# A change to a kernel

A Trainium2 kernel in raw Bass. Each change is traced through the code before it is run; then its result is given, and at the end why.

## The inputs

From the reference program:

~~~python
D_MODEL = 1024
BATCH = 1
SEQ = 256
DEPTH = 2
N_A_LAYERS = DEPTH // 2
N_B_LAYERS = DEPTH - N_A_LAYERS
EPS = 1e-6
HG_EXPAND = 128
HG_HEADS = D_MODEL // HG_EXPAND
HG_DK = D_MODEL // HG_HEADS
HG_DV = D_MODEL // HG_HEADS
HG_CHUNK = 64
DIL_GROUPS = ((128, 1), (512, 4), (2048, 16))
N_GROUPS = len(DIL_GROUPS)
HEAD_DIM = 128
KV_PER_GROUP = 2
Q_PER_KV = 2
Q_WIDTH = N_GROUPS * KV_PER_GROUP * Q_PER_KV * HEAD_DIM
KV_WIDTH = N_GROUPS * KV_PER_GROUP * HEAD_DIM
ATT_OUT_WIDTH = KV_PER_GROUP * Q_PER_KV * HEAD_DIM
ROT_DIM = HEAD_DIM // 4
ROPE_THETA = 500000.0
Q_BLOCK = 128
PEER_HEADS = 8
PEER_TOPK = 16
N_KEYS = 128
N_EXPERTS = N_KEYS * N_KEYS
PEER_DKEY = 256
PEER_CHUNK = 128
kernel_name = "yoco_hgrn2_dilated_attn_peer"
_drawn_inputs = setup_inputs
def setup_inputs(seed: int = 0) -> dict:
    key = jax.random.key(seed)
    ks = jax.random.split(key, 20)
    nrm = jax.random.normal
    D = D_MODEL
    return {
        "x": nrm(ks[0], (BATCH, SEQ, D), jnp.float32),
        "hgrn_norm": 1.0 + 0.02 * nrm(ks[1], (N_A_LAYERS, D), jnp.float32),
        "hgrn_w_in": nrm(ks[2], (N_A_LAYERS, D, 4 * D), jnp.float32) * D ** -0.5,
        "hgrn_lb_logits": 0.1 * nrm(ks[3], (N_A_LAYERS + 1, D), jnp.float32),
        "hgrn_out_norm": 1.0 + 0.02 * nrm(ks[4], (N_A_LAYERS, HG_DV), jnp.float32),
        "hgrn_w_out": nrm(ks[5], (N_A_LAYERS, D, D), jnp.float32) * D ** -0.5,
        "kv_norm": 1.0 + 0.02 * nrm(ks[6], (D,), jnp.float32),
        "w_kv": nrm(ks[7], (D, 2 * KV_WIDTH), jnp.float32) * D ** -0.5,
        "k_norm": 1.0 + 0.02 * nrm(ks[8], (HEAD_DIM,), jnp.float32),
        "attn_norm": 1.0 + 0.02 * nrm(ks[9], (N_B_LAYERS, D), jnp.float32),
        "w_q": nrm(ks[10], (N_B_LAYERS, D, Q_WIDTH), jnp.float32) * D ** -0.5,
        "q_norm": 1.0 + 0.02 * nrm(ks[11], (N_B_LAYERS, HEAD_DIM), jnp.float32),
        "w_o": nrm(ks[12], (N_B_LAYERS, ATT_OUT_WIDTH, D), jnp.float32) * ATT_OUT_WIDTH ** -0.5,
        "ffn_norm": 1.0 + 0.02 * nrm(ks[13], (DEPTH, D), jnp.float32),
        "peer_w_q": nrm(ks[14], (DEPTH, D, PEER_HEADS * PEER_DKEY), jnp.float32) * D ** -0.5,
        "peer_sub_keys": nrm(ks[15], (DEPTH, 2, N_KEYS, PEER_DKEY // 2), jnp.float32) * (PEER_DKEY // 2) ** -0.5,
        "peer_u": nrm(ks[16], (DEPTH, N_EXPERTS, D), jnp.float32) * D ** -0.5,
        "peer_v": nrm(ks[17], (DEPTH, N_EXPERTS, D), jnp.float32) * PEER_HEADS ** -0.5,
    }
def setup_inputs(seed=0):
    import zlib
    import numpy as np
    out = dict(_drawn_inputs(seed))
    spreads = {}
    factors = {'kv_norm': 5.058, 'k_norm': 6.104, 'attn_norm': 7.297, 'q_norm': 6.089}
    for name, (base, spread) in spreads.items():
        noise = np.random.default_rng([zlib.crc32(name.encode()), seed]).standard_normal(out[name].shape)
        drawn = base * np.exp(spread * noise) if base else spread * noise
        out[name] = __import__('jax').numpy.asarray(drawn.astype(out[name].dtype))
    for name, factor in factors.items():
        out[name] = (out[name] * factor).astype(out[name].dtype)
    return out
~~~

## The kernel

This version passes the check below. Parts that the changes do not touch are left out, as marked.

~~~python
import concourse.bass as bass
from concourse import mybir
from contextlib import ExitStack
F32 = mybir.dt.float32
U32 = mybir.dt.uint32
U8 = mybir.dt.uint8
ALU = mybir.AluOpType
ACT = mybir.ActivationFunctionType
AX = mybir.AxisListType
P = 128
D = 1024
KT_D = D // P
TILES = 2
# ... lines 14 to 19 stand in the diff
NKH = N_GROUPS * KV_PER_GROUP
NJH = KV_PER_GROUP * Q_PER_KV
HALF_ROT = HD // 8
HEADS = 8
TOPK = 16
PART = 2
PARTS = ((0, 1), (1, 1), (2, 2), (4, 2), (6, 2))
N_KEYS = 128
N_EXPERTS = N_KEYS * N_KEYS
PHASES = 4
RING = 8
GROUPS = TOPK // RING
ROUNDS = HEADS * GROUPS
SLOTS = HEADS * TOPK
WRING = 4
CHUNK = 2048
LAST_ROWS = 2
GELU_CUBE = 0.044715
GELU_SCALE = 0.7978845608028654
# ... lines 39 to 44 stand in the diff
LENT_FIRST = W_KV + W_P1 - W_P0 - LENT
GAIN_ROWS = 5
ROW_HG, ROW_KV, ROW_ATT, ROW_F0, ROW_F1 = range(GAIN_ROWS)
GAIN_HG = GAIN_KV = 0
# ... lines 49 to 56 left out
class Chain:
    def __init__(self, engine, sem):
        self.engine, self.sem, self.n, self.base, self.step = engine, sem, 0, 0, None
    def tick(self, ins):
        self.n += 1
        ins.then_inc(self.sem, 1)
    def link(self, ins):
        self.tick(ins)
        self.engine.wait_ge(self.sem, self.base + self.n if self.step is None else self.step + (self.base + self.n))
    def enter(self, i, per):
        self.base, self.n, self.per, self.step = self.base + self.n, 0, per, i * per
# ... lines 68 to 73 stand in the diff
        self.banks = 0
        self.transposes = 0
        self.normed = 0
        self.pairs = 0
        self.met = {}
    def next(self, name, n=1):
        self.met[name] = self.met.get(name, 0) + n
        return self.met[name]
def build(nc, x_d, wall_d, gains_d, lb_d, headg_d, rope_d, amask_d, lmask_d, ident_d, iota_d, skt_d,
          u_d, v_d, out_d):
    ctx = ExitStack()
    with ctx:
        def sb(name, shape, dt=F32):
            return ctx.enter_context(nc.sbuf_tensor(name, shape, dt))
        def sem(name):
            return ctx.enter_context(nc.semaphore(name))
        u_ring = sb("u_ring", [P, RING, D])
        v_ring = sb("v_ring", [P, RING, D])
# ... lines 92 to 95 left out
        xp = sb("xp", [P, TILES, D])
        xn = sb("xn", [P, D])
        xT = sb("xT", [P, KT_D, P])
        gains = sb("gains", [P, 3, D])
        headg = sb("headg", [P, 3, HD])
# ... lines 101 to 104 left out
        lmask = sb("lmask", [P, LEVELS + 1, P], U8)
        ident = sb("ident", [P, P])
# ... lines 107 to 110 left out
        gate_all = sb("gate_all", [P, PHASES * SLOTS])
# ... lines 112 to 114 left out
        qT, kT, bT, eT, qe, ke, vi, gi, on, sT, raw, state = (part(n * D, D) for n in range(12))
# ... lines 116 to 127 left out
        ms = sb("ms", [P, 16])
        rs = sb("rs", [P, 16])
# ... lines 130 to 154 left out
        def pb(name, width):
            return ctx.enter_context(nc.psum_tensor(name, [P, width], F32))
        acc = pb("acc", D)
        bank = [pb("bank0", 512), pb("bank1", 512)]
        tr = pb("tr", D)
        scp = pb("scp", D)
        x_in = sem("x_in")
        consts_in = sem("consts_in")
        later_in = sem("later_in")
        late_in = sem("late_in")
        gain_in = sem("gain_in")
        w_in = [sem(f"w_in{r}") for r in range(WRING)]
        lent_in = [sem("lent_in_u"), sem("lent_in_v")]
        w_used = sem("w_used")
        bank_read = sem("bank_read")
        u_in = [sem(f"u_in{r}") for r in range(RING)]
        v_in = [sem(f"v_in{r}") for r in range(RING)]
        u_used = sem("u_used")
        v_used = sem("v_used")
        pool_tick = sem("pool_tick")
# ... lines 175 to 185 left out
        to_transpose = sem("to_transpose")
# ... lines 187 to 189 left out
        value = sem("value")
        projected = sem("projected")
# ... lines 192 to 203 left out
        PHASE_OF = [(0, 0), (0, 1), (1, 0), (1, 1)]
# ... lines 205 to 229 left out
        def _(sp):
# ... lines 231 to 233 left out
            for dst, src in (gain(GAIN_HG, ROW_HG), (ident[:, :], ident_d), (lbl[:, :, :], lb_d)):
                sp.dma_start(dst, src).then_inc(consts_in, 16)
            sp.sem_inc(w_used, WRING)
            at = 0
            def stream(at, first, count, lent=0):
                whole = count // WRING
                with sp.Fori(0, whole) as i:
                    for j in range(WRING):
                        sp.wait_ge(w_used, i * WRING + (at + j + 1 - lent))
                        sp.dma_start(w_ring[:, (at + j) % WRING, :],
                                     wall_d[bass.ds(i * WRING + (first + j), 1), :, :].rearrange("o p n -> p (o n)"))\
                          .then_inc(w_in[(at + j) % WRING], 16)
                for j in range(whole * WRING, count):
                    sp.wait_ge(w_used, at + j + 1 - lent)
                    sp.dma_start(w_ring[:, (at + j) % WRING, :], wall_d[first + j]).then_inc(w_in[(at + j) % WRING], 16)
                return at + count
            at = stream(at, W_IN, WRING)
            for dst, src in ((on, lmask_d), (headg[:, :, :], headg_d), gain(GAIN_F0, ROW_F0), (skt[:, :, :, :], skt_d),
                             (iota[:, :], iota_d), (h[:, 1, :], x_d[1]), gain(GAIN_ATT, ROW_ATT)):
                sp.dma_start(dst, src).then_inc(later_in, 16)
            at = stream(at, WRING, W_OUT - WRING)
            for n in range(LENT // 2):
                sp.dma_start(lent[n], wall_d[W_P1 - LENT + n]).then_inc(lent_in[0], 16)
            at = stream(at, W_OUT, W_KV - W_OUT)
            for n in range(LENT // 2, LENT):
                sp.dma_start(lent[n], wall_d[W_P1 - LENT + n]).then_inc(lent_in[1], 16)
            assert at == LENT_FIRST
            at += LENT
            at = stream(at, W_IN, WRING, LENT)
            at = stream(at, WRING, W_KV - WRING)
            at = stream(at, W_P0, W_P1 - W_P0)
            sp.wait_ge(mixed, TILES)
            for dst, src in ((amask, amask_d), gain(GAIN_KV, ROW_KV), (rope[:, :, :, :], rope_d)):
                sp.dma_start(dst, src).then_inc(late_in, 16)
            for t in range(TILES):
                at = stream(at, W_KV, W_P0 - W_KV)
                if t == 0:
                    sp.wait_ge(acc_read, 1)
                    dst, src = gain(GAIN_F1, ROW_F1)
                    sp.dma_start(dst, src).then_inc(gain_in, 16)
                at = stream(at, W_P1, W_END - W_P1)
            sp.wait_ge(acc_read, PHASES - 1)
            sp.dma_start(out_d[0], h[:, 0, :]).then_inc(stored, 16)
            for c in range(2):
                s = slice(c * 512, (c + 1) * 512)
                sp.wait_ge(acc_read, PHASES + c)
                sp.dma_start(out_d[1, :, s], h[:, 1, s]).then_inc(stored, 16)
            sp.wait_ge(stored, 16 * 3)
        @block.gpsimd
        def _(pool):
            nc.gpsimd.memset(qe, 0.0).then_inc(cleared, 1)
            nc.gpsimd.memset(sT, 0.0).then_inc(cleared, 1)
            pool.sem_inc(v_used, 1)
            with pool.Fori(0, PHASES * HEADS) as i:
                pool.wait_ge(idx_ready, i + 1)
                for g in range(GROUPS):
                    pool.wait_ge(v_used, i * TOPK + (g * RING + 1))
                    nc.gpsimd.tensor_copy(idx_cur[:, g * RING:(g + 1) * RING],
                                          idx_all[:, bass.ds(i * TOPK + g * RING, RING)]).then_inc(idx_set, 1)
                    pool.wait_ge(idx_set, i * GROUPS + (g + 1))
                    for ring, table, arrived, used, credit in ((u_ring, u_d, u_in, u_used, 0),
                                                               (v_ring, v_d, v_in, v_used, 1)):
                        for r in range(RING):
                            pool.wait_ge(used, i * TOPK + (g * RING + r + 1 + credit))
                            pool.sem_inc(pool_tick, 1)
                            nc.gpsimd.indirect_dma_start(
                                out=ring[:, r, :], out_offset=None, in_=table,
                                in_offset=bass.IndirectOffsetOnAxis(ap=idx_cur[:, g * RING + r:g * RING + r + 1], axis=0))\
                                .then_inc(arrived[r], 16)
        @block.vector
        def _(dve):
# ... lines 305 to 307 left out
            link, tick = chain.link, chain.tick
            count = Count()
            def tt(out, a, b, op):
                return V.tensor_tensor(out, a, b, op)
            def wait_next(sem, n=1):
                dve.wait_ge(sem, count.next(sem.name, n))
            def over(ap, n):
                return ap.unsqueeze(2).to_broadcast([P, ap.shape[1], n])
            def rsqrt(n, count_of):
                y, m, t = rs[:, 0:n], ms[:, 0:n], rt[:, 0:n]
                link(V.tensor_scalar(m, m, 1.0 / count_of, EPS, ALU.mult, ALU.add))
                link(V.tensor_scalar(t.bitcast(U32), m.bitcast(U32), 1, None, ALU.logical_shift_right))
                tick(V.tensor_scalar(y.bitcast(U32), t.bitcast(U32), -1.0, RSQRT_SEED, ALU.mult, ALU.add))
                link(V.tensor_scalar(m, m, -0.5, None, ALU.mult))
                for _ in range(3):
                    if n == 1:
                        link(V.scalar_tensor_tensor(out=t, in0=y, scalar=m, in1=y, op0=ALU.mult, op1=ALU.mult))
                    else:
                        link(tt(t, y, y, ALU.mult))
                        link(tt(t, t, m, ALU.mult))
                    link(V.scalar_tensor_tensor(out=y, in0=t, scalar=1.5, in1=y, op0=ALU.add, op1=ALU.mult))
# ... lines 329 to 332 left out
            def head_rsqrt(src, n):
                link(V.tensor_reduce(ms[:, 0:n], src.rearrange("p (n e) -> p n e", n=n), AX.X, ALU.add))
                rsqrt(n, HD)
            def scale_gain(t, gain, dst, scale):
# ... lines 337 to 340 left out
                dve.sem_inc(to_transpose, 1)
            def ask():
                dve.sem_inc(argument, 1)
            def answer():
                wait_next(value)
# ... lines 346 to 349 left out
            def gate_by(x, th):
                link(V.scalar_tensor_tensor(out=x, in0=th, scalar=1.0, in1=x, op0=ALU.add, op1=ALU.mult))
            def heads_of(a, n=HG_HEADS):
                return a.rearrange("p (n e) -> p n e", n=n)
# ... lines 354 to 363 left out
            def hgrn(t):
# ... lines 365 to 375 left out
                wait_next(projected)
# ... lines 377 to 403 left out
                wait_next(projected)
                gate_by(qT, ke)
                dve.sem_inc(operands, 1)
                for level in range(LEVELS + 1):
                    if level < LEVELS:
                        answer()
                        q_dst, k_dst = level_buffers[(level + 1) % 2]
                        tick(decay(level + 1, 1, q_dst, qT))
                        link(decay(level + 1, 0, k_dst, kT))
                        dve.sem_inc(operands, 1)
                        if level + 2 <= LEVELS:
                            exponents(level + 2)
                    if level % 2 == 0:
                        yield
# ... lines 418 to 425 stand in the diff
                        link(tt(heads_of(eT), b3[:, :, P - 1:P].to_broadcast([P, HG_HEADS, P]), b3, ALU.subtract))
                        ask()
                        answer()
                        link(tt(ke, kT, eT, ALU.mult))
                        dve.sem_inc(to_transpose, 1)
                        count.transposes += 1
                if t > 0:
                    ask()
# ... lines 434 to 452 stand in the diff
            def rotate(x, n, t):
                x3 = heads_of(x, n)
                x1, x2 = x3[:, :, 0:HALF_ROT], x3[:, :, HALF_ROT:2 * HALF_ROT]
                cos, sin = (rope[:, t, m:m + 1, :].to_broadcast([P, n, HALF_ROT]) for m in range(2))
                tick(tt(rp[:, 0, 0:n, :], x1, cos, ALU.mult))
                tick(tt(rp[:, 1, 0:n, :], x2, sin, ALU.mult))
                tick(tt(rp[:, 2, 0:n, :], x2, cos, ALU.mult))
                link(tt(rp[:, 3, 0:n, :], x1, sin, ALU.mult))
                tick(tt(x1, rp[:, 0, 0:n, :], rp[:, 1, 0:n, :], ALU.subtract))
# ... lines 462 to 467 left out
            def attention(t):
# ... lines 469 to 478 left out
                wait_next(projected)
                norm_heads(ks, NKH, 1)
                rotate(ks, NKH, t)
                dve.sem_inc(to_transpose, 1)
                count.transposes += 1
                yield
                wait_next(projected)
                norm_heads(qs, NQH, 2)
                rotate(qs, NQH, t)
                dve.sem_inc(to_transpose, 1)
# ... lines 489 to 510 left out
                dve.sem_inc(to_transpose, 1)
# ... lines 512 to 518 left out
            def key_part(p):
                lo, heads = PARTS[p]
                if p < 3:
                    wait_next(projected)
# ... lines 523 to 535 left out
            def pair_part(phase, p):
                layer, t = PHASE_OF[phase]
                lo, heads = PARTS[p]
# ... lines 539 to 544 left out
                g3 = gate_all[:, phase * SLOTS + lo * TOPK:phase * SLOTS + (lo + heads) * TOPK]\
# ... lines 546 to 552 left out
                link(tt(hot_n, over(abf[:, 0:heads, :, :].rearrange("p n a k -> p (n a k)"), TOPK),
                        iota[:, :].unsqueeze(1).to_broadcast([P, 2 * heads * TOPK, TOPK]), ALU.is_equal))
                h4 = hot_n.rearrange("p (m k) n -> p m k n", k=TOPK)
                link(tt(h4, h4, tif[:, 0:heads, :, :].rearrange("p n a k -> p (n a) k").unsqueeze(2)
                        .to_broadcast([P, 2 * heads, TOPK, TOPK]), ALU.mult))
                link(V.tensor_reduce(ef[:, 0:heads, :, :].rearrange("p n a k -> p (n a k)"), hot_n, AX.X, ALU.add))
                link(V.scalar_tensor_tensor(out=en[:, 0:heads, :], in0=ef[:, 0:heads, 0, :], scalar=float(N_KEYS),
                                            in1=ef[:, 0:heads, 1, :],
                                            op0=ALU.mult, op1=ALU.add))
# ... lines 562 to 567 stand in the diff
                link(V.scalar_tensor_tensor(out=g3, in0=g3, scalar=0.5, in1=over(gsum[:, 0:heads], TOPK), op0=ALU.mult,
                                            op1=ALU.mult))
            def route(phase):
# ... lines 571 to 582 stand in the diff
                    count.transposes += 1
                    dve.sem_inc(to_transpose, 1)
                count.normed = count.transposes
                dve.sem_inc(mixed, 1)
                token_rsqrt(t)
                link(V.tensor_copy(xr[:, t:t + 1], rs[:, 0:1]))
                dve.sem_inc(factor_ready, 1)
                yield
                dve.wait_ge(transposed, count.normed)
                link(V.tensor_scalar(xp[:, t, :], xp[:, t, :], xr[:, t:t + 1], None, ALU.mult))
                count.chunks += 8
                count.banks += 10
# ... lines 595 to 608 stand in the diff
                return (attention if layer else hgrn)(t)
            def gather(phase, lo, hi):
                layer, t = PHASE_OF[phase]
                first = phase * ROUNDS + lo
                def round_of(i, n):
                    at = lambda per, value: value if i is None else i * (GROUPS * per) + value
                    g = (lo + n) % GROUPS
                    c = slice(g * RING, (g + 1) * RING)
                    for r in range(RING):
                        dve.wait_ge(u_in[r], at(16, 16 * (first + n + 1)))
                        V.scalar_tensor_tensor(out=u_ring[:, r, :], in0=u_ring[:, r, :], scalar=1.0, in1=xp[:, t, :],
                                               op0=ALU.mult, op1=ALU.mult,
                                               accum_out=z[:, g * RING + r:g * RING + r + 1]).then_inc(u_used, 1)
                    dve.wait_ge(u_used, at(RING, RING + (first + n + 1) * RING))
                    gate = (first + n) * RING
                    gate = gate_all[:, gate:gate + RING] if i is None else gate_all[:, bass.ds(i * (GROUPS * RING) + gate, RING)]
# ... lines 625 to 629 left out
                    dve.wait_ge(ez_ready, at(1, first + n + 1))
# ... lines 631 to 646 left out
                elif hi == ROUNDS:
# ... lines 648 to 651 left out
                    dve.wait_ge(v_in[r0], 16 * PHASES * ROUNDS)
                    link(V.tensor_scalar(last, last, weight(r0), None, ALU.mult))
                    for r in range(r0 + 1, RING):
                        dve.wait_ge(v_in[r], 16 * PHASES * ROUNDS)
# ... lines 656 to 667 left out
        def _(act):
# ... lines 669 to 672 left out
            def wait_next(sem, n=1):
                act.wait_ge(sem, count.next(sem.name, n))
            def give(out, in_, func, **more):
                wait_next(argument)
                link(A.activation(out, in_, func, **more))
                act.sem_inc(value, 1)
            def take_transposes(*copies):
                count.transposes += 1
                act.wait_ge(transposed, count.transposes)
                for n, (dst, src) in enumerate(copies):
                    (link if n == len(copies) - 1 else tick)(A.activation(dst, src, ACT.Copy))
                act.sem_inc(transposes_read, 1)
            def take_width(dst):
                take_transposes(*((dst[:, 4 * c:4 * c + 4, :].rearrange("p n t -> p (n t)"), tr[:, c * 512:(c + 1) * 512])
                                  for c in range(2)))
            def take_bank(chunks, *moves):
                count.chunks += chunks
                act.wait_ge(w_used, WRING + count.chunks)
# ... lines 691 to 696 left out
            def hgrn(t):
                def take_half(c, *moves):
                    s = slice(c * 512, (c + 1) * 512)
                    take_bank(2, *((dst[:, s], 0, 512, func, scale) for dst, func, scale in moves))
                tanh_of = lambda dst: (dst, ACT.Tanh, 0.5)
# ... lines 702 to 705 left out
                act.sem_inc(projected, 1)
# ... lines 707 to 709 left out
                give(eT, eT, ACT.Exp)
                take_half(1, (qT, ACT.Copy, 0.5), tanh_of(ke))
                act.sem_inc(projected, 1)
                take_half(0, (vi, ACT.Copy, 1.0))
                yield
                for level in range(2, LEVELS + 1):
                    give(eT, eT, ACT.Exp)
                    if level == 4:
                        take_half(1, (vi, ACT.Copy, 1.0))
# ... lines 719 to 745 stand in the diff
                take_bank(2, (ks[:, 0:512], 0, 512, ACT.Copy, 1.0))
                yield
                take_bank(2, (ks[:, 512:768], 0, 256, ACT.Copy, 1.0), (val[:, t, 0:256], 256, 256, ACT.Copy, 1.0))
                take_bank(2, (val[:, t, 256:768], 0, 512, ACT.Copy, 1.0))
                act.sem_inc(projected, 1)
                yield
                take_width(xT)
                take_bank(2, (qs[:, 0:512], 0, 512, ACT.Copy, 1.0))
# ... lines 754 to 758 left out
                act.sem_inc(projected, 1)
# ... lines 760 to 766 left out
                for j in range(NJH):
                    wait_next(argument)
                    link(A.activation(pr[:, 0:3 * nk], pr[:, 0:3 * nk], ACT.Exp, bias=nmx[:, j:j + 1],
                                      accum_out=den[:, j:j + 1]))
                    act.sem_inc(probs_ready, 1)
                    blocks = [(0, min(4, nb))] + ([(4, nb)] if nb > 4 else [])
# ... lines 773 to 779 left out
            def route_part(phase, p):
                lo, heads = PARTS[p]
# ... lines 782 to 788 left out
            def route(phase):
                layer, t = PHASE_OF[phase]
                def queries(c):
                    take_bank(2, (qpT[:, 4 * c:4 * c + 4, :].rearrange("p n t -> p (n t)"), 0, 512, ACT.Copy, 1.0))
                def scores(c):
                    wait_next(scored)
                    act.wait_ge(factor_ready, phase + 1)
                    link(A.activation(s_all[:, 2 * c:2 * c + 2, :, :].rearrange("p n a k -> p (n a k)"),
                                      bank[count.banks % 2][:, :], ACT.Copy, scale=xr[:, t:t + 1]))
                    act.sem_inc(bank_read, 1)
                    count.banks += 1
                def head(n):
                    take_bank(1, (qpT[:, 2 * n:2 * n + 2, :].rearrange("p n t -> p (n t)"), 0, 256, ACT.Copy, 1.0))
                    wait_next(scored)
                    act.wait_ge(factor_ready, phase + 1)
                    link(A.activation(s_all[:, n, :, :].rearrange("p a k -> p (a k)"),
                                      bank[count.banks % 2][:, 0:256], ACT.Copy, scale=xr[:, t:t + 1]))
# ... lines 806 to 813 stand in the diff
                route_part(phase, 0)
                queries(1)
                queries(2)
                scores(1)
# ... lines 818 to 822 left out
                act.sem_inc(projected, 1)
                yield rest(phase)
            def mixer(phase):
                layer, t = PHASE_OF[phase]
                return (attention if layer else hgrn)(t)
            def gather(phase, lo, hi):
                first = phase * ROUNDS + lo
                def round_of(i, n):
                    at = lambda per, value: value if i is None else i * (GROUPS * per) + value
                    g = (lo + n) % GROUPS
                    c = slice(g * RING, (g + 1) * RING)
                    act.wait_ge(zi_ready, at(1, first + n + 1))
                    A.activation(ez[:, c], zi[:, c], ACT.Tanh, scale=GELU_SCALE).then_inc(ez_ready, 1)
                    act.wait_ge(act_ready, at(1, first + n + 1))
                    for r in range(rows_for_pe(phase, lo + n)):
                        act.wait_ge(v_used, at(RING, (first + n) * RING + r + 2))
                        A.activation(diag[:, r, :], ident[:, :], ACT.Copy,
                                     scale=act_w[:, g * RING + r:g * RING + r + 1]).then_inc(diag_ready, 1)
# ... lines 841 to 851 left out
        def _(pe):
            M = nc.tensor.matmul
            count = Count()
            def wait_next(sem, n=1):
                pe.wait_ge(sem, count.next(sem.name, n))
            def transpose(blocks):
                if count.transposes:
                    pe.wait_ge(transposes_read, count.transposes)
                if count.pairs:
                    pe.wait_ge(pair_read, count.pairs)
                for n, src in enumerate(blocks):
                    ins = nc.tensor.transpose(tr[:, n * P:(n + 1) * P], src, ident[:, :])
                ins.then_inc(transposed, 1)
                count.transposes += 1
# ... lines 866 to 878 stand in the diff
                return [a[:, n * P:(n + 1) * P] for n in range(KT_D)]
            def take_turn():
                if count.banks >= 2:
                    pe.wait_ge(bank_read, count.banks - 1)
                count.banks += 1
                return bank[(count.banks - 1) % 2]
            def next_chunk():
                n = count.chunks
                count.chunks += 1
                if LENT_FIRST <= n < LENT_FIRST + LENT:
                    pe.wait_ge(lent_in[2 * (n - LENT_FIRST) // LENT], 16 * (LENT // 2))
# ... lines 890 to 900 stand in the diff
                                for k in range(KT_D):
                                    ins = M(out[:, (2 * c + b) * P:(2 * c + b + 1) * P], w[:, k, b * P:(b + 1) * P],
                                            xT[:, k, :], start=k == 0, stop=k == KT_D - 1)
                        else:
                            for k in range(KT_D):
                                ins = M(out[:, c * 256:(c + 1) * 256], xT[:, k, :], w[:, k, :], start=k == 0,
                                        stop=k == KT_D - 1)
                        ins.then_inc(w_used, 1)
            def hgrn(t):
                def scores(level):
                    wait_next(operands)
                    if count.pairs >= 2:
                        pe.wait_ge(pair_read, count.pairs - 1)
                    pair = (scp, tr)[count.pairs % 2]
                    count.pairs += 1
# ... lines 916 to 922 stand in the diff
                yield
                project(2, True)
                yield
                project(1, True)
                project(1, False)
# ... lines 928 to 939 stand in the diff
                pe.wait_ge(pair_read, count.pairs)
                wait_next(projected, 3)
                for n in range(HG_HEADS):
                    s = slice(n * P, (n + 1) * P)
                    ins = M(scp[:, s], sT[:, s], vi[:, s], start=True, stop=t == 0)
                    if t > 0:
# ... lines 946 to 952 stand in the diff
                    pe.wait_ge(pair_read, count.pairs - 1)
                    for n in range(HG_HEADS):
                        ins = nc.tensor.transpose(tr[:, n * P:(n + 1) * P], ke[:, n * P:(n + 1) * P], ident[:, :])
                    ins.then_inc(transposed, 1)
                    count.transposes += 1
                    pe.wait_ge(transposes_read, count.transposes)
                    for n in range(HG_HEADS):
                        s = slice(n * P, (n + 1) * P)
# ... lines 961 to 968 stand in the diff
                project(1, False)
                yield
                project(2, False)
                yield
                transpose_new(width(xn))
                project(1, False)
                yield
                project(2, False)
# ... lines 977 to 983 left out
                def score(j):
                    pe.wait_ge(pair_read, count.pairs)
                    for g in range(N_GROUPS):
                        ins = M(scp[:, g * nk:(g + 1) * nk], qhT[:, g * NJH + j, :],
                                keyT[:, g * KV_PER_GROUP + j // Q_PER_KV, 0:nk], start=True, stop=True)
                    ins.then_inc(pair_full, 1)
# ... lines 990 to 992 left out
                for j in range(NJH):
# ... lines 994 to 998 left out
                    for n in range(3 * (t + 1)):
                        g, b = divmod(n, t + 1)
                        kv = g * KV_PER_GROUP + j // Q_PER_KV
                        ins = M(o[:, j * HD:(j + 1) * HD], prT[:, n, :], val[:, b, kv * HD:(kv + 1) * HD],
                                start=n == 0, stop=n == 3 * (t + 1) - 1)
                    ins.then_inc(pv_done, 1)
# ... lines 1005 to 1007 left out
                for c in range(2):
                    out = take_turn()
                    w = next_chunk().rearrange("p (k n) -> p k n", k=4)
                    for k in range(4):
                        ins = M(out[:, :], xT[:, k, :], w[:, k, :], start=k == 0, stop=k == 3)
                    ins.then_inc(w_used, 1)
                yield
            def transpose_probs(blocks):
                pe.wait_ge(transposes_read, count.transposes)
                for n, src in enumerate(blocks):
                    ins = nc.tensor.transpose(tr[:, n * P:(n + 1) * P], src, ident[:, :])
                ins.then_inc(transposed, 1)
                count.transposes += 1
            def rest(phase):
                for p in range(2, len(PARTS)):
                    yield
# ... lines 1024 to 1031 stand in the diff
                    turn_of[c] = count.banks
                def scores(c):
                    out = take_turn()
                    pe.wait_ge(bank_read, turn_of[c])
                    for b in range(4):
                        ins = M(out[:, b * P:(b + 1) * P], qpT[:, 4 * c + b, :], skt[:, layer, b % 2, :], start=True,
                                stop=True)
                    ins.then_inc(scored, 1)
                def head(n):
                    pe.wait_ge(transposes_read, count.transposes)
                    out = take_turn()
                    w = next_chunk().rearrange("p (k n) -> p k n", k=KT_D)
                    for b in range(2):
                        for k in range(KT_D):
                            ins = M(out[:, b * P:(b + 1) * P], w[:, k, b * P:(b + 1) * P], xT[:, k, :], start=k == 0,
                                    stop=k == KT_D - 1)
                    ins.then_inc(w_used, 1)
# ... lines 1049 to 1054 stand in the diff
                        ins = M(out[:, b * P:(b + 1) * P], qpT[:, 2 * n + b, :], skt[:, layer, b, :], start=True, stop=True)
                    ins.then_inc(scored, 1)
                head(0)
# ... lines 1058 to 1074 stand in the diff
            def mixer(phase):
                layer, t = PHASE_OF[phase]
                return (attention if layer else hgrn)(t)
            level_buffers = ((qe, ke), (xn[:, :], raw))
            def gather(phase, lo, hi):
                layer, t = PHASE_OF[phase]
                first = phase * ROUNDS + lo
                halves = [slice(0, 512), slice(512, D)]
                def round_of(i, n):
                    at = lambda per, value: value if i is None else i * (GROUPS * per) + value
                    count_of = rows_for_pe(phase, lo + n)
                    for r in range(count_of):
                        pe.wait_ge(diag_ready, at(RING, (first + n) * RING + r + 1))
                        pe.wait_ge(v_in[r], at(16, 16 * (first + n + 1)))
                        for s in halves:
                            ins = M(acc[:, s], diag[:, r, :], v_ring[:, r, s], start=False,
                                    stop=hi == ROUNDS and n == hi - lo - 1 and r == count_of - 1)
                        ins.then_inc(v_used, 1)
# ... lines 1093 to 1106 left out
                if hi == ROUNDS:
                    pe.wait_ge(v_used, 1 + RING + SLOTS * (phase + 1) - (RING - rows_for_pe(phase, ROUNDS - 1)))
# ... lines 1109 to 1125 left out
    headg = np.ascontiguousarray(np.broadcast_to(
        np.stack([get["hgrn_out_norm"][0], get["k_norm"], get["q_norm"][0]])[None], (P, 3, HD)))
# ... lines 1128 to 1142 left out
    for level in range(1, LEVELS + 1):
        w = P >> level
        level_masks.append((i // (2 * w) == j // (2 * w)) & ((i // w) % 2 == 1) & ((j // w) % 2 == 0))
    lmask = np.stack(level_masks, 1).astype(np.float32).reshape(P, -1)
# ... lines 1147 to 1160 left out
~~~

## The check

Each version is built for the chip and then run in the instruction-level simulator with its race detector on. The run must end, and the outputs must be finite and agree with the reference within bounds. A version can fail by a data race, a semaphore race, a deadlock, NaN or inf, wrong values, a read of memory that it has not written, or a refusal by the build. The simulator fills memory that was never written with NaN and refuses most reads of bytes that still belong to an earlier tile. The race detector takes semaphore waits and drains, with what follows from them, as order. Queue order serves between TensorE's matmuls and transposes, except in the row-tile case below; on another engine it does not order a compute instruction's write after an earlier compute instruction's read, whatever the distance. It also counts as data races, when nothing orders them, two engines on one PSUM bank and 32-partition quadrant, reads included; two matmuls from different row tiles of one tiling mode into one bank and quadrant; and two Pool instructions in which different Q7 cores both read or both write the same 16 partitions, the cores being counted from each operand's start partition. A wait on an engine's compute instruction covers its earlier compute instructions. Most reads of SBUF or PSUM bytes last written under another tensor's name are refused, padding included.

## Change 1, to the kernel above

~~~diff
--- before.py
+++ after.py
@@ -14,6 +14,7 @@
 EPS = 1e-6
 HG_HEADS = D // P
 LEVELS = 7
+HALF = P // 2
 HD = 128
 N_GROUPS, KV_PER_GROUP, Q_PER_KV = 3, 2, 2
 NQH = N_GROUPS * KV_PER_GROUP * Q_PER_KV
@@ -39,6 +40,7 @@
 LOWEST = -3.0e38
 EARLY, LATER, LATE = 3, 7, 3
 ROW_LINKS = 4
+PIECES = (((0, 512, 2, 0), (512, 256, 1, 512), (768, 256, 1, 0)), ((0, 512, 1, 0), (512, 512, 1, 512)))
 RSQRT_SEED = float(0x5F3759DF)
 LENT = 8
 W_IN, W_OUT, W_KV, W_Q, W_O, W_P0, W_P1, W_END = 0, 16, 20, 26, 32, 34, 42, 50
@@ -68,6 +70,8 @@
     def leave(self, count):
         assert self.n == self.per, self.n
         self.base, self.n, self.step = self.base + count * self.per, 0, None
+def later_half(a, level):
+    return a.rearrange("p (b s w) -> p b s w", s=2, w=P >> level)[:, :, 1, :]
 class Count:
     def __init__(self):
         self.chunks = 0
@@ -418,8 +422,15 @@
                     from_pe()
                     pair = (scp, tr)[count.pairs % 2]
                     count.pairs += 1
-                    link(V.copy_predicated(heads_of(sT), lmask[:, level:level + 1, :].to_broadcast([P, HG_HEADS, P]),
-                                           heads_of(pair[:, :])))
+                    if level:
+                        w = P >> level
+                        mask = later_half(lmask[:, level, :], level).unsqueeze(1)\
+                            .to_broadcast([P, HG_HEADS, HALF // w, w])
+                        link(V.copy_predicated(later_half(sT, level).rearrange("p (n b) w -> p n b w", n=HG_HEADS), mask,
+                                               pair[:, 0:512].rearrange("p (n b w) -> p n b w", n=HG_HEADS, w=w)))
+                    else:
+                        link(V.copy_predicated(heads_of(sT), lmask[:, 0:1, :].to_broadcast([P, HG_HEADS, P]),
+                                               heads_of(pair[:, :])))
                     pair_is_read()
                     if level == LEVELS - 1 and t == 0:
                         b3 = heads_of(bT)
@@ -434,19 +445,32 @@
                     answer()
                     link(tt(qe, qT, eT, ALU.mult))
                 dve.sem_inc(operands, 1)
+                def gates(c):
+                    s = slice(c * 512, (c + 1) * 512)
+                    gate_by(gi[:, s], on[:, s])
+                    g3 = heads_of(gi[:, s], HG_HEADS // 2)
+                    link(tt(g3, g3, headg[:, 0:1, :].to_broadcast([P, HG_HEADS // 2, HD]), ALU.mult))
                 wait_next(projected, 2)
-                gate_by(gi, on)
-                link(tt(heads_of(gi), heads_of(gi), headg[:, 0:1, :].to_broadcast([P, HG_HEADS, HD]), ALU.mult))
+                gates(0)
                 yield
                 from_pe()
                 answer()
-                head_rsqrt(eT, HG_HEADS)
-                link(tt(heads_of(qT), heads_of(scp[:, :]), over(rs[:, 0:HG_HEADS], HD), ALU.mult))
+                link(V.tensor_reduce(ms[:, 4:8], heads_of(eT[:, 512:D], 4), AX.X, ALU.add))
+                answer()
+                rsqrt(HG_HEADS, HD)
+                for c in range(2):
+                    if c == 1:
+                        wait_next(projected)
+                        gates(1)
+                    for n in range(4 * c, 4 * c + 4):
+                        s = slice(n * P, (n + 1) * P)
+                        (link if n % 4 == 3 else tick)(
+                            V.scalar_tensor_tensor(out=on[:, s], in0=scp[:, s], scalar=rs[:, n:n + 1], in1=gi[:, s],
+                                                   op0=ALU.mult, op1=ALU.mult))
+                    dve.sem_inc(to_transpose, 1)
+                    count.transposes += 1
                 pair_is_read()
                 count.pairs += 1
-                link(tt(on, qT, gi, ALU.mult))
-                dve.sem_inc(to_transpose, 1)
-                count.transposes += 1
                 yield
                 count.chunks += 16
                 count.banks += 8
@@ -562,6 +586,10 @@
                 V.tensor_scalar(idx_all[:, phase * SLOTS + lo * TOPK:phase * SLOTS + (lo + heads) * TOPK],
                                 en[:, 0:heads, :].rearrange("p n k -> p (n k)"), float(layer * N_EXPERTS), None, ALU.add)\
                     .then_inc(idx_ready, heads)
+            def gate_part(phase, p):
+                lo, heads = PARTS[p]
+                g3 = gate_all[:, phase * SLOTS + lo * TOPK:phase * SLOTS + (lo + heads) * TOPK]\
+                    .rearrange("p (n k) -> p n k", n=heads)
                 answer()
                 link(V.tensor_reduce(gsum[:, 0:heads], g3, AX.X, ALU.add))
                 link(V.reciprocal(gsum[:, 0:heads], gsum[:, 0:heads]))
@@ -571,12 +599,12 @@
                 layer, t = PHASE_OF[phase]
                 if phase == TILES:
                     dve.wait_ge(gain_in, 16)
-                for c in range(2):
-                    s = slice(c * 512, (c + 1) * 512)
-                    count.chunks += (2, 1)[layer]
+                for first, width, of, _ in PIECES[layer]:
+                    s = slice(first, first + width)
+                    count.chunks += of
                     dve.wait_ge(w_used, WRING + count.chunks)
                     hc = h[:, t, s]
-                    link(tt(hc, hc, bank[count.banks % 2][:, :], ALU.add))
+                    link(tt(hc, hc, bank[count.banks % 2][:, 0:width], ALU.add))
                     dve.sem_inc(bank_read, 1)
                     count.banks += 1
                     link(tt(xp[:, t, s], hc, gains[:, (GAIN_F0, GAIN_F1)[layer], s], ALU.mult))
@@ -595,14 +623,17 @@
                 key_part(0)
                 pair_part(phase, 0)
                 yield
+                gate_part(phase, 0)
                 key_part(1)
                 pair_part(phase, 1)
                 yield rest(phase)
             def rest(phase):
+                gate_part(phase, 1)
                 for p in range(2, len(PARTS)):
                     key_part(p)
                     yield
                     pair_part(phase, p)
+                    gate_part(phase, p)
                     yield
             def mixer(phase):
                 layer, t = PHASE_OF[phase]
@@ -719,27 +750,33 @@
                         act.sem_inc(projected, 1)
                     elif level == 6:
                         take_half(0, (gi, ACT.Copy, 0.5), tanh_of(on))
+                        act.sem_inc(projected, 1)
                     if level % 2 == 0:
                         yield
                 if t == 0:
                     give(eT, eT, ACT.Exp)
-                take_half(1, (gi, ACT.Copy, 0.5), tanh_of(on))
-                act.sem_inc(projected, 1)
                 yield
                 if t > 0:
                     give(eT, bT, ACT.Exp)
                 act.wait_ge(pair_full, count.next(pair_full.name, LEVELS + 2))
-                link(A.activation(eT, scp[:, :], ACT.Square))
+                link(A.activation(eT[:, 512:D], scp[:, 512:D], ACT.Square))
                 act.sem_inc(value, 1)
+                for n in range(4):
+                    s = slice(n * P, (n + 1) * P)
+                    (link if n == 3 else tick)(A.activation(eT[:, s], scp[:, s], ACT.Square, accum_out=ms[:, n:n + 1]))
+                act.sem_inc(value, 1)
+                take_half(1, (gi, ACT.Copy, 0.5), tanh_of(on))
+                act.sem_inc(projected, 1)
                 if t == 0:
                     take_width(qe.rearrange("p (n t) -> p n t", n=HG_HEADS))
                     wait_next(state_full)
                     link(A.activation(state, acc[:, :], ACT.Copy))
                     act.sem_inc(state_read, 1)
                 yield
-                take_width(xT)
+                for c in range(2):
+                    take_transposes((xT[:, 4 * c:4 * c + 4, :].rearrange("p n t -> p (n t)"), tr[:, c * 512:(c + 1) * 512]))
                 count.chunks += 4
-                count.banks += 2
+                count.banks += 3
                 yield
             def attention(t):
                 take_width(xT)
@@ -806,8 +843,9 @@
                     act.sem_inc(bank_read, 1)
                     count.banks += 1
                     act.sem_inc(projected, 1)
-                for c in range(2):
-                    take_transposes((xT[:, 4 * c:4 * c + 4, :].rearrange("p n t -> p (n t)"), tr[:, c * 512:(c + 1) * 512]))
+                for first, width, _, at in PIECES[layer]:
+                    take_transposes((xT[:, first // P:(first + width) // P, :].rearrange("p n t -> p (n t)"),
+                                     tr[:, at:at + width]))
                 head(0)
                 head(1)
                 yield
@@ -866,13 +904,13 @@
             def transpose_new(blocks):
                 wait_next(to_transpose)
                 transpose(blocks)
-            def transpose_half(blocks, c):
+            def transpose_part(blocks, n, at):
                 wait_next(to_transpose)
-                if c == 0:
-                    pe.wait_ge(transposes_read, count.transposes)
+                pe.wait_ge(transposes_read, count.transposes - min(n, 1))
+                if n == 0:
                     pe.wait_ge(pair_read, count.pairs)
-                for n, src in enumerate(blocks):
-                    ins = nc.tensor.transpose(tr[:, c * 512 + n * P:c * 512 + (n + 1) * P], src, ident[:, :])
+                for m, src in enumerate(blocks):
+                    ins = nc.tensor.transpose(tr[:, at + m * P:at + (m + 1) * P], src, ident[:, :])
                 ins.then_inc(transposed, 1)
                 count.transposes += 1
             def width(a):
@@ -890,11 +928,21 @@
                     return lent[n - LENT_FIRST]
                 pe.wait_ge(w_in[n % WRING], 16 * (n // WRING + (1 if n < LENT_FIRST else 1 - LENT // WRING)))
                 return w_ring[:, n % WRING, :]
+            def project_chunk(out, c):
+                w = next_chunk().rearrange("p (k n) -> p k n", k=KT_D)
+                for k in range(KT_D):
+                    ins = M(out[:, c * 256:(c + 1) * 256], xT[:, k, :], w[:, k, :], start=k == 0, stop=k == KT_D - 1)
+                ins.then_inc(w_used, 1)
+            def lent_read(chunks):
+                pe.wait_ge(w_used, WRING + LENT_FIRST + chunks)
+                pe.sem_inc(u_used if chunks <= LENT // 2 else v_used, 2)
             def project(turns, across):
                 pe.wait_ge(transposes_read, count.transposes)
                 for _ in range(turns):
                     out = take_turn()
                     for c in range(2):
+                        if LENT_FIRST < count.chunks < LENT_FIRST + LENT:
+                            lent_read(count.chunks - LENT_FIRST)
                         w = next_chunk().rearrange("p (k n) -> p k n", k=KT_D)
                         if across:
                             for b in range(2):
@@ -916,7 +964,11 @@
                     q, k = level_buffers[level % 2] if level else (qT, kT)
                     for n in range(HG_HEADS):
                         s = slice(n * P, (n + 1) * P)
-                        ins = M(pair[:, s], k[:, s], q[:, s], start=True, stop=True)
+                        if level:
+                            ins = M(pair[:, n * HALF:(n + 1) * HALF].rearrange("p (b w) -> p b w", w=P >> level),
+                                    k[:, s], later_half(q[:, s], level), start=True, stop=True)
+                        else:
+                            ins = M(pair[:, s], k[:, s], q[:, s], start=True, stop=True)
                     ins.then_inc(pair_full, 1)
                 transpose_new(width(xn))
                 project(1, True)
@@ -928,12 +980,12 @@
                 yield
                 for level in range(0, LEVELS + 1, 2):
                     scores(level)
-                    if level == 6:
-                        project(1, False)
                     scores(level + 1)
                     if level < 4:
                         project(1, False)
                     yield
+                gate = take_turn()
+                project_chunk(gate, 0)
                 if t > 0:
                     pe.wait_ge(state_read, 1)
                 wait_next(operands)
@@ -946,7 +998,8 @@
                         ins = M(scp[:, s], qe[:, s], state[:, s], start=False, stop=True)
                 ins.then_inc(pair_full, 1)
                 count.pairs += 1
-                count.next(projected.name)
+                count.next(projected.name, 2)
+                project_chunk(gate, 1)
                 if t == 0:
                     wait_next(to_transpose)
                     pe.wait_ge(transposes_read, count.transposes)
@@ -961,8 +1014,18 @@
                         ins = M(acc[:, s], qe[:, s], vi[:, s], start=True, stop=True)
                     ins.then_inc(state_full, 1)
                 yield
-                transpose_new(width(on))
-                project(2, False)
+                for c in range(2):
+                    transpose_part(width(on)[4 * c:4 * c + 4], c, c * 512)
+                out = take_turn()
+                w = next_chunk().rearrange("p (k n) -> p k n", k=KT_D)
+                for k in range(KT_D):
+                    if k % 4 == 0:
+                        pe.wait_ge(transposes_read, count.transposes - 1 + k // 4)
+                    ins = M(out[:, 0:256], xT[:, k, :], w[:, k, :], start=k == 0, stop=k == KT_D - 1)
+                ins.then_inc(w_used, 1)
+                project_chunk(out, 1)
+                for _ in range(2):
+                    project_chunk(take_turn(), 0)
                 yield
             def attention(t):
                 transpose_new(width(xn))
@@ -1024,8 +1087,8 @@
                     yield
             def route(phase):
                 layer, t = PHASE_OF[phase]
-                for c in range(2):
-                    transpose_half([xp[:, t, n * P:(n + 1) * P] for n in range(4 * c, 4 * c + 4)], c)
+                for n, (first, width, _, at) in enumerate(PIECES[layer]):
+                    transpose_part([xp[:, t, c:c + P] for c in range(first, first + width, P)], n, at)
                 turn_of = {}
                 def queries(c):
                     project(1, True)
@@ -1049,6 +1112,8 @@
                     turn = count.banks
                     if phase == 0:
                         pe.wait_ge(later_in, 16 * LATER)
+                        if n == 1:
+                            lent_read(1)
                     out = take_turn()
                     pe.wait_ge(bank_read, turn)
                     for b in range(2):
@@ -1058,17 +1123,13 @@
                 head(1)
                 yield
                 queries(1)
-                if phase == 0:
-                    pe.wait_ge(w_used, WRING + count.chunks)
-                    pe.sem_inc(u_used, RING)
                 queries(2)
                 scores(1)
                 scores(2)
                 yield
                 queries(3)
                 if phase == 0:
-                    pe.wait_ge(w_used, WRING + count.chunks)
-                    pe.sem_inc(v_used, RING)
+                    lent_read(LENT)
                 scores(3)
                 count.next(projected.name, 3)
                 yield rest(phase)
~~~

### Trace

1. Hunks in order.
- Constants `HALF` = 64, `PIECES`, and `later_half`.
- DVE `hgrn`: levels 1 to 7 copy a compact `pair[:, 0:512]` into the later halves of `sT`.
- DVE `hgrn` end: `gates(c)`, `ms`/`rs`, output to `on` in halves, two `to_transpose`.
- DVE `pair_part` is split, with `gate_part` moved behind yields and into `rest`.
- DVE `route` iterates `PIECES`.
- ACT: Square in two parts with `accum_out=ms`, gi half 1 later, `projected` at level 6, two transpose takes, `banks += 3`.
- PE: `transpose_part`, `project_chunk`, `lent_read` (credits `u_used`/`v_used` by 2), strided score matmuls, a split gate turn, a third output turn.

2. Compact scores. `k[:, s]` is stationary and `later_half(q[:, s], level)` is moving. At level 1, w=64 and b=1; at level 4, w=8 and b=8; at level 7, w=1 and b=64. The moving size is always 64 columns, and the output `pair[:, n*64:(n+1)*64]` viewed as (b, w) has the same shape. Eight heads fill 512 fp32, exactly one 2 KiB bank. Each matmul is a complete group with `start=True, stop=True`, so a start clearing the bank's bits hurts nobody: the Trainium skill's PSUM page says that only bits are cleared.

3. Do the copied columns match? `sT` splits as (b s w): at level 4 that gives 64 blocks of w=8 with step 16, regrouped as 8 heads × 8. The mask gives 8 blocks of 8, broadcast over heads; the source is n=8, b=8, w=8. The three agree, with three free dims each. The dropped columns have `(i // w) % 2 == 0`, where the mask is zero if i is the query index in the free dim. The causal condition, i odd block and j even block, needs that. Level 0 keeps the full form. The unwritten upper bank of the pair is not read at levels 1 to 7. The final `scp` write covers all eight heads before the Squares.

4. Chunks and turns in `hgrn` on PE. Turns 1 to 4 are across, turn 5 is vi half 0, and level pairs 0 and 2 give turns 6 and 7. The old level 6 projection becomes `gate`, turn 8. Chunks are 14 + 2 = 16, as DVE's `count.chunks += 16; count.banks += 8`. ACT reads vi0, vi1, gi0, gi1 in that order. Turn 8 waits `bank_read` 7-1 = 6, so vi1, its bank's last user, has been read.

5. `projected`. ACT raises it for the first pair, q, vi at level 4, gi0 at level 6, then gi1: five. DVE waits 1, 2, then `wait_next(projected, 2)` = 4 (gi0), then 5 (gi1). PE waits 3 and adds 2, giving 5. The counts close.

6. Can the split gate deadlock? PE issues `project_chunk(gate, 0)`, the `scp` matmuls with `pair_full`, then `project_chunk(gate, 1)`. ACT waits for `pair_full` 9 = `LEVELS + 2`, squares, then takes gi1, which needs only that second chunk. The chunk is ahead of every later PE wait, including `wait_next(to_transpose)` for ke. xT stays intact there: at t=0 ACT's next take writes `qe`. No cycle.

7. Squares and `ms`. ACT writes eT[512:1024] and raises `value`; DVE reduces it to ms[:, 4:8]. ACT then writes eT[0:512] and ms[:, 0:4], the last linked, and raises `value` again. DVE answers twice before `rsqrt` reads all eight. Does an older DVE access of eT or ms clash? DVE's linked work precedes `sem_inc(operands)`, PE waits on that, and ACT waits `pair_full`. Ordered. DVE reads `scp` only after the second answer, so ACT and DVE do not meet in its banks.

8. `on` halves. `gates(0)` touches only 0:512 while ACT may write 512:1024. `gates(1)` follows `projected` 5. The last stt per half is linked before `to_transpose`. PE's first part waits `pair_read` 9, raised after both halves; DVE needs nothing from PE behind that wait, so it closes. The second part uses tr's other bank.

9. Output projection. The first chunk waits `transposes_read` at count-1 for k=0 and count for k=4, matching ACT's two copies. Turns 9, 10, 11 carry 2, 1, 1 chunks, as `PIECES[0]`. Turn 11 reuses turn 9's bank after `bank_read` 9. Could DVE's turn 9 increment precede ACT's turn 8? The second on-transpose depends on `projected` 5, which follows gi1's bank read. It cannot. ACT's `banks += 3` agrees.

10. Piece transposes: 0:512 at 0, 512:768 at 512, 768:1024 at 0. The third waits `transposes_read` at count-1, so piece 0 has been read from the reused bank. Does ACT overwrite xT while PE projects? These transposes are issued behind all projection matmuls, and the Trainium skill's TensorE page says matmuls complete in program order. Layer 1 gives pieces at 0 and 512. `head(0)` waits for every read.

11. Ring credits. `LENT_FIRST` = 20+42-34-8 = 20. `head(0)`, `head(1)` read chunks 20 and 21; `lent_read(1)` waits `w_used` 25. `queries(1)` calls `lent_read` with 2 and 3, `queries(2)` with 4 and 5, `queries(3)` with 6 and 7, then `lent_read(LENT)`. Values 1 to 4 give `u_used` 8; 5 to 8 give `v_used` 8. Each waits for its own chunk: k=4 waits 28, chunk 23 done. A 2048-element chunk is two ring rows, and Pool's row r waits r+1 (u) or r+2 with its own credit (v). After `lent_read(5)`, `v_used` is 3 and only rows 0 and 1 pass. The `lent` layout is left out.

12. Can DVE's `u_used` increment stand in for a PE credit? If DVE consumed row 0 before `lent_read(4)`, Pool's wait for 7 could be met early. `route` on DVE now hands over `rest` before part 1's answer. Inside `rest`, however, `gate_part(phase, 1)` and `key_part(2)` come before its first yield. `key_part(2)` waits a `projected` that ACT raises after `queries(2)` and `scores(1)`, behind PE's `lent_read(4)`. With that step ahead of the first gather, all eight u credits precede DVE's. The driver between `rest` and `gather` is left out. For v, the matmul increments sit on PE's queue behind `lent_read(LENT)`.

13. `gate_part` answers. Part 0's answer precedes `pair_part(phase, 1)`, part 1's comes first in `rest`, and later parts answer right after their pair. The order of answers is kept unless another mixer's ask intervenes; the same hidden driver decides. `lo`, `heads` and `g3` are recomputed, so no name is missing.

14. Weighing. Bank turns, `projected`, `value`, transposes and the compact layout all close. The riskiest new access is Pool's gather into ring rows released two at a time. It closes by `pe.wait_ge(w_used, WRING + LENT_FIRST + chunks)` with the first step of `rest`. The remaining doubt is a semaphore race on `u_used` should the hidden driver gather first. The forecast is a pass.

Verdict before the run: it passes the check (chance of passing: 75 in 100).

### Result

The version failed with a semaphore race.

~~~text
SemaphoreRace: DVE (I-1084) increments semaphore 129:u_used from 8 to 9 and is not ordered after Pool (I-518)'s wait for it >= 3, which can be met by PE (I-6825) (incremented it to 4) and also by this update: on hardware the wait may pass after either.
~~~

## Trying a fix

The message concerns DVE's increment of `u_used` from 8 to 9, Pool's wait for 3 (row 2 of the first round), and PE's increment to 4. `lent_read(1)` to `lent_read(4)` now raise the count to 2, 4, 6 and 8. Row 0's `u_in[0]` orders DVE only after Pool's wait for 1, hence after the first credit. The old single credit of `RING` covered every row. Step 12 relied on `key_part(2)` for the rest; the left-out driver likely gathers before that step. DVE's increment is then ordered neither after Pool's wait for 3 nor after PE's second credit; 5 and 7 are exposed alike. DVE must see all eight credits before its first increment; waiting there keeps PE's early releases. `v_used` needs no mending: its later increments follow on PE.

~~~diff
--- before.py
+++ after.py
@@ -642,4 +642,6 @@
                 layer, t = PHASE_OF[phase]
                 first = phase * ROUNDS + lo
+                if first == 0:
+                    dve.wait_ge(u_used, RING)
                 def round_of(i, n):
                     at = lambda per, value: value if i is None else i * (GROUPS * per) + value
~~~

Before DVE's first increment only PE raises `u_used`, so a wait for 8 orders DVE behind all four credits and covers Pool's waits for 3, 5 and 7. A deadlock is unlikely: `lent_read(4)` needs chunk 23 and the bank read of head 1's scores, neither of which needs the gather. The remaining risk is the left-out driver: it might gather a head before its `gate_part`, giving wrong values that the race hid. Chance of passing: 80 in 100.

The patched version passed the check.

The run confirms that a wait for eight credits removes the race and adds no deadlock or wrong value; the patched version was not run on a chip. It cures the fault: DVE's first increment now follows every PE credit. DVE gives up starting row 0 before `lent_read(4)`; Pool's early gathers stay. "DVE must see all eight credits" is too strong: following Pool's eight waits would serve. The driver's order was guessed.

## Why change 1 failed

An increment that a `wait_ge` did not count is safe when it is ordered after the wait, or after the increments that the wait counted. The message reports a DVE increment that is ordered after neither. Before the change, one `pe.sem_inc(u_used, RING)` met every first-round u wait at once, so any DVE increment that followed row 0's gather also followed that credit.

On a chip. With the counter already at 8, as in the reported update, the wait passing late does no harm. A DVE increment arriving while PE's credits were incomplete could release a row early. Harm on a chip is unclear (not run).

The trace in hindsight. Step 12 asked the right question, and the order it wanted would have been enough: with DVE behind all eight credits, the patched version passes. It took that order from `key_part(2)` on the condition that this call comes ahead of the first gather, and it left the condition open, since the driver between `rest` and `gather` is left out. The message shows that the order was missing; that the value stood at 8 in this run is no order.

Step 11 had the values 2, 4, 6, 8 and Pool's `r+1` waits, but did not compare them with the earlier single jump to 8. That comparison shows that `u_in[0]` now vouches for the first credit alone.

Step 14 made the false step: it said that the gather into the released rows closes "with the first step of `rest`", as if the condition of step 12 held. It named the race on `u_used` as the remaining doubt and forecast a pass all the same.

To carry over. When one bulk credit is split into steps on a semaphore that another engine also raises, check for each remaining `wait_ge` whether the other engine's first increment is ordered after that wait or after the steps that meet it; a count that happens to be complete in one run is not such an order.
